# A change to a kernel

A Trainium2 kernel in raw Bass. Each change is traced through the code before it is run; then its result is given, and at the end why.

## The inputs

From the reference program:

~~~python
D_MODEL = 1024
BATCH = 1
SEQ = 256
DEPTH = 2
CHUNK = 64
N_A_LAYERS = DEPTH // 2
N_B_LAYERS = DEPTH - N_A_LAYERS
EPS = 1e-6
MA_HEADS = 8
MA_QK = 64
MA_V = D_MODEL // MA_HEADS
MA_CONV = 4
MA_QK_COLS = 2 * MA_HEADS * MA_QK
MA_PROJ = MA_QK_COLS + 2 * D_MODEL + 2 * MA_HEADS
SB_HEADS = 16
SB_DIM = D_MODEL // SB_HEADS
SB_BLOCK = 128
PEER_HEADS = 8
PEER_NKEYS = 128
PEER_EXPERTS = PEER_NKEYS * PEER_NKEYS
PEER_QDIM = 256
PEER_TOPK = 16
PEER_BLOCK = 128
N_EVEN = (DEPTH + 1) // 2
N_ODD = DEPTH // 2
DIFF_HEADS = 4
DIFF_QK_DIM = 64
DIFF_V_DIM = 2 * DIFF_QK_DIM
ATTN_Q_BLOCK = 128
MOBA_HEADS = 4
MOBA_HEAD_DIM = 128
MOBA_BLOCK = 256
MOBA_TOPK = 3
MOBA_Q_CHUNK = 64
DIFF_QK_W = DIFF_HEADS * 2 * DIFF_QK_DIM
DIFF_V_W = DIFF_HEADS * DIFF_V_DIM
MOBA_W = MOBA_HEADS * MOBA_HEAD_DIM
HY_IN_W = 2 * DIFF_QK_W + DIFF_V_W + 3 * MOBA_W
HY_MIX_W = DIFF_V_W + MOBA_W
GLA_HEADS = 4
GLA_K_W = D_MODEL // 2
GLA_V_W = D_MODEL
GLA_DK = GLA_K_W // GLA_HEADS
LN_EPS = 1e-5
def setup_inputs(seed=0):
    out = dict(first_inputs(seed))
    for name, value in second_inputs(seed + 1).items():
        if name != "x":
            out[name + "_2"] = value
    return out
def setup_inputs(seed=0):
    import zlib
    import numpy as np
    out = dict(_drawn_inputs(seed))
    spreads = {}
    factors = {'ada_b': 3.009,
     'norm_mix_g': 5.918,
     'norm_ffn_g': 4.028,
     'ma_hnorm_g': 7.322,
     'kv_ada_b': 8.0,
     'kv_norm_g': 7.892,
     'k_norm_g': 8.0,
     'sb_q_norm_g': 8.0,
     'diff_lambda_2': 2.998,
     'diff_subln_2': 30.19,
     'gla_b_gate_2': 8.0,
     'gla_norm_2': 26.594}
    for name, (base, spread) in spreads.items():
        noise = np.random.default_rng([zlib.crc32(name.encode()), seed]).standard_normal(out[name].shape)
        drawn = base * np.exp(spread * noise) if base else spread * noise
        out[name] = jnp.asarray(drawn.astype(out[name].dtype))
    for name, factor in factors.items():
        out[name] = (out[name] * factor).astype(out[name].dtype)
    return out
~~~

## The kernel

This version passes the check below. Parts that the changes do not touch are left out, as marked.

~~~python
import math
import numpy as np
import concourse.bass as bass
from concourse import mybir
from concourse.alu_op_type import AluOpType as ALU
from contextlib import ExitStack
D = 1024
T = 256
TB = T // 128
RING = 4
SPLITS = 3
EPS = 1e-6
# ... lines 13 to 22 left out
FIRST = {}
POS, ADA_POS, KINDS, BOUNDS = [], [], [], []
for _name, _pattern, _n in SEGMENTS:
    FIRST[_name] = len(POS)
# ... lines 27 to 30 left out
ADA_ROWS = len(ADA_POS) // 8
SPLIT_TURNS = (0, 1, 2, 4, 5, 6, 7, 8)
NORMS = {"mix0": (0, 0, 1), "ffn0": (1, 3, 4), "kv": (2, 8, 9), "mix1": (3, 6, 7), "ffn1": (4, 11, 12)}
LN_TURNS = {6: 0, 7: 1, 8: 2}
# ... lines 35 to 49 left out
def build(nc, io, out):
# ... lines 51 to 57 left out
    with ctx:
        def sem(name):
            return ctx.enter_context(nc.semaphore(name))
        def sbuf(name, shape, dtype=fp32):
            return ctx.enter_context(nc.sbuf_tensor(name, shape, dtype))
        ring = sbuf("weight_ring", [128, RING, D])
        x = sbuf("x", [128, TB, D])
        ident = sbuf("ident", [128, 128])
        iota = sbuf("iota", [128, 128])
        stat = sbuf("stat", [128, 256])
        wsplit = sbuf("weight_split", [128, SPLITS, 2, D], fp32r)
        hTsplit = sbuf("hT_split", [128, 2, 8, T], fp32r)
        hidden = sbuf("hidden_split", [128, 3, 2, T], fp32r)
        mods = sbuf("mods", [128, ADA_ROWS, 8])
# ... lines 72 to 79 stand in the diff
        tok = arena[:, 3 * D:5 * D].rearrange("p (a n) -> p a n", a=TB)
        COMMON = 5 * D
        normed_low = arena[:, 0:2 * D].rearrange("p (c t) -> p c t", t=T)
        normed_tok = arena[:, 3 * D:5 * D].rearrange("p (c t) -> p c t", t=T)
        HIGH, REST = 0, 1
# ... lines 85 to 107 left out
        after_dve = Chain(dve, "dve_step_done")
# ... lines 109 to 114 left out
        mods_in = sem("mods_in")
# ... lines 116 to 134 left out
        turned = sem("turned")
        turned_out = sem("turned_out")
        high_ready = sem("weight_high_ready")
        split_ready = sem("weight_split_ready")
        x_split_ready = sem("hT_split_ready")
# ... lines 140 to 146 left out
        def passes(out_, stationary, moving, start, stop):
            order = ((HIGH, HIGH), (HIGH, REST), (REST, HIGH))
            for n, (s_part, m_part) in enumerate(order):
                mm = pe.matmul(out_, stationary(s_part), moving(m_part), start=start and n == 0, stop=stop and n == 2,
                               skip_group_check=True)
            return mm
        def refilled(eng, n):
            pos = POS[n - 1] + RING
            eng.wait_ge(tile_full[slot(pos)], full(pos))
        def high(n, i=0, step=1):
            d = stride(POS, n, step, 2) if not isinstance(i, int) else 0
            act.wait_ge(tile_full[slot(POS[n])], i * (16 * d // RING) + full(POS[n]))
            if n >= SPLITS:
                act.wait_ge(tiles_used, i * step + (n - SPLITS + 1))
            act.activation(wsplit[:, n % SPLITS, HIGH, :], ring[:, slot(POS[n]), :], ACT.Copy).then_inc(high_ready, 1)
# ... lines 162 to 164 left out
        def rest(eng, n, i=0, step=1):
            eng.wait_ge(high_ready, i * step + (n + 1))
            w = wsplit[:, n % SPLITS]
            eng.tensor_tensor(w[:, REST, :], ring[:, slot(POS[n]), :], w[:, HIGH, :].bitcast(fp32), ALU.subtract).then_inc(split_ready, 1)
        def rests_pool(n0, count):
            if n0:
                pool.wait_ge(split_ready, n0)
                refilled(pool, n0)
# ... lines 173 to 180 stand in the diff
                    pe.wait_ge(split_ready, n0 + c + 1)
                w = wsplit[:, (n0 + c) % SPLITS]
                for b in range(TB) if tb is None else (tb,):
                    for half in range(2):
                        mm = passes(ps[:, bank + 2 * b + half, :], lambda part: rows_of(part, c)[:, b * 128:(b + 1) * 128],
                                    lambda part: w[:, part, half * 512:(half + 1) * 512], c == 0, c == 7)
# ... lines 187 to 202 left out
        def lin_cols(n, dst, i=0, step=1, turn=None, split=None):
            pe.wait_ge(split_ready, i * step + (n + 1))
# ... lines 205 to 211 left out
        def gate_w(part):
            return hidden[:, 0, part, 0:128].rearrange("p (c g) -> p c g", c=8)
        def gate_w_act(src):
            act.activation(gate_w(HIGH), src, ACT.Copy).then_inc(gate_w_high, 1)
        def gate_w_dve(n, src):
            dve.wait_ge(gate_w_high, n + 1)
            dve.tensor_tensor(gate_w(REST), src, gate_w(HIGH).bitcast(fp32), ALU.subtract).then_inc(gate_w_ready, 1)
# ... lines 219 to 226 stand in the diff
        def turn_pe(n, src):
            for g in range(4):
                tb, cg = divmod(g, 2)
                if cg == 0 and n in X_TURNS:
                    pe.wait_ge(x_ready if tb else x_half, X_TURNS[n])
                elif cg == 0:
                    pe.wait_ge(src_ready, src_count(n) + tb + 1)
                if g == 0 and n >= 1:
                    pe.wait_ge(turned_out, 4 * n)
                for q in range(4):
# ... lines 237 to 254 stand in the diff
            for g in range(4):
                tb, cg = divmod(g, 2)
                if cg == 0:
                    hold_pe(between if tb else ahead, bank if tb else ahead_bank)
                if cg == 0 and n in X_TURNS:
                    pe.wait_ge(x_ready if tb else x_half, X_TURNS[n])
                elif cg == 0 and n != 3:
                    pe.wait_ge(src_ready, src_count(n) + tb + 1)
                if g == 0 and n >= 1:
                    pe.wait_ge(turned_out, 4 * n)
                for q in range(4):
                    c = 4 * cg + q
# ... lines 267 to 297 stand in the diff
        var = stat[:, 2:4]
        std = stat[:, 4:6]
        rstd = stat[:, 6:8]
        def sqrt_table_act():
            act.activation(stat[:, 8:9], ident[:, 0:1], ACT.Sqrt)
        def rms_act(k, n0=None):
# ... lines 304 to 307 left out
            def root(tb):
                act.wait_ge(rms_var, 2 * k + tb + 1)
                act.activation(std[:, tb:tb + 1], var[:, tb:tb + 1], ACT.Sqrt).then_inc(rms_std, 1)
# ... lines 311 to 330 left out
        def rows_done(k, tb, done_tiles):
            if tb:
                dve.wait_ge(tiles_used, done_tiles)
# ... lines 334 to 340 left out
        def residual_dve(k, gate_k, gate, done_tiles, n0, rms=None, bank=0):
# ... lines 342 to 347 left out
            rows_done(k, 1, done_tiles)
            after_dve(gated_dve(1, gate, bank))
            if rms is not None:
                rms_var_dve(rms, 0)
            add_dve(1)
            if rms is not None:
# ... lines 354 to 368 stand in the diff
            rows_done(4 + k, tb, done_tiles)
            y = ps[:, bank + 2 * tb:bank + 2 * tb + 2, :].rearrange("p a b -> p (a b)")
# ... lines 371 to 377 left out
            after_dve(dve.reciprocal(rstd[:, tb:tb + 1], std[:, tb:tb + 1]))
        def ln_unit_dve(k, tb):
# ... lines 380 to 393 stand in the diff
            dve.wait_ge(rows_in, 16 * 2 * (k + 1))
# ... lines 395 to 424 left out
        def mod_sum_pe(row, acc, bank, i=0):
# ... lines 426 to 431 left out
        def mod_out_dve(row, bank, i=0):
# ... lines 433 to 435 left out
        def scale_dve(norm):
            k, _, scale = NORMS[norm]
# ... lines 438 to 440 left out
        def gate_spread_pe(k, bank):
            row = GATE_ROW[k]
            pe.wait_ge(mod_ready, row + 1)
            for c in range(8):
                mm = pe.matmul(ps[:, bank + c // 4, (c % 4) * 128:(c % 4 + 1) * 128], mods[:, row, c:c + 1].broadcast_to([128, 128]), ident[:],
                               start=True, stop=True)
            mm.then_inc(gate_spread, 1)
        def gate_act(k, bank, dst):
            act.wait_ge(gate_spread, k + 1)
            act.activation(dst, ps[:, bank:bank + 2, :].rearrange("p a b -> p (a b)"), ACT.Copy).then_inc(gate_ready, 1)
# ... lines 451 to 453 left out
        def dense_pe(n0, n, jbefore, turn_n):
# ... lines 455 to 476 left out
            def turn(i, first):
# ... lines 478 to 516 left out
        def dense_dve(n0, n, jbefore, pbefore, factor):
# ... lines 518 to 532 left out
            def step(j, p1, p2, i, wait, ps_=None):
# ... lines 534 to 554 left out
        ml_wg, ml_bif, ml_conv_w = ml(8, 16), ml(2, parts=8), ml(8, 4)
# ... lines 556 to 558 left out
        ml_i, ml_f, ml_lnf, ml_F, ml_u, ml_M, ml_sum, ml_nm = (ml(T, parts=8) for _ in range(8))
# ... lines 560 to 569 left out
        ml_par, ml_gates, ml_fabs, ml_exp, ml_ln, ml_M_r, ml_msum, ml_nm_ready, ml_M_out, ml_M_in = (sem("mlstm_" + s) for s in (
# ... lines 571 to 578 left out
        ML_T = FIRST["mlstm"]
        ML_O = FIRST["mlstm_out"]
        QK_BANK = (4, 5, 0, 1, 2, 3, 4, 5)
        def mlstm_pool():
# ... lines 583 to 585 left out
            for dst, src in ((ml_wg, io["ml_wg"]), (ml_bif, io["ml_bif"]), (ml_conv_w, io["ml_conv_w"]), (ml_mask, io["ml_mask"]),
                             (ml_sel, io["ml_sel"]), (ml_pick, io["ml_pick"]), (ml_hnorm, io["ml_hnorm"])):
                pool.dma_start(dst, src).then_inc(ml_par, 16)
            rests_pool(ML_T, 3)
            pool.wait_ge(ml_M_r, 1)
            pool.dma_start(ml_rows.rearrange("(h t) -> h t", t=T), ml_M).then_inc(ml_M_out, 16)
            for n in range(ML_T + 3, ML_T + 5):
# ... lines 593 to 605 stand in the diff
                for c in range(8):
                    chunk_split(0, c)
                    mm = passes(ps[0:8, 6 + g, 0:T], lambda part: gate_w(part)[:, c, 8 * g:8 * g + 8], lambda part: hTsplit[:, part, c, :],
                                c == 0, c == 7)
            mm.then_inc(ml_gates, 1)
            for c in range(8):
                if c >= 6:
                    pe.wait_ge(ml_conv, c - 5)
                lin_cols(ML_T + c, ps[:, QK_BANK[c], 0:T])
            pe.wait_ge(ml_conv, 6)
            def scores(h):
# ... lines 617 to 688 left out
        def mlstm_act():
# ... lines 690 to 703 left out
            def silu(c):
# ... lines 705 to 708 left out
                else:
                    act.wait_ge(ml_ones_set, 1)
                    for odd in range(2):
                        p = slice(64 * odd, 64 * odd + 64)
                        step = act.activation(ml_keys[p, 2 * (c - 4) + odd, :], y[p], ACT.Silu)
# ... lines 714 to 726 left out
            def decay(h):
# ... lines 728 to 730 left out
                for at, src, lo, tb in ((0, ml_arg, 0, 0), (128, ml_Mb, 128, 0), (T, ml_arg, 128, 1)):
                    step = act.activation(ml_e[:, h % 2, at:at + 128], src[:, h, lo:lo + 128], ACT.Exp, scale=-1.0, bias=ml_cols[:, tb, h:h + 1])
# ... lines 733 to 750 left out
            for h in range(8):
# ... lines 752 to 757 left out
                act.activation(ml_th[:, h % 2], ps[:, 6 + h % 2, 0:T], ACT.Tanh, scale=0.5).then_inc(ml_th_r, 1)
# ... lines 759 to 773 left out
        def mlstm_dve():
# ... lines 775 to 783 left out
            dve.wait_ge(mods_in, 16 * 3)
# ... lines 785 to 787 left out
            norm_turn_dve(0, normed_low)
            dve.wait_ge(ml_par, 16 * 7)
            gate_w_dve(0, ml_wg)
            dve.wait_ge(ml_gates, 1)
            dve.wait_ge(ml_ones_set, 3)
            after_dve(dve.tensor_scalar(ml_i, ps[0:8, 6, 0:T], ml_bif[:, 0:1], None, ALU.add))
            after_dve(dve.tensor_scalar(ml_f, ps[0:8, 7, 0:T], ml_bif[:, 1:2], None, ALU.add))
            dve.scalar_tensor_tensor(out=ml_lnf, in0=ml_f, scalar=-1.0, in1=ml_f, op0=ALU.mult, op1=ALU.max).then_inc(ml_fabs, 1)
            after_dve(dve.tensor_scalar(ml_hnorm, ml_hnorm, 0.5, None, ALU.mult))
            dve.wait_ge(ml_ln, 1)
            after_dve(dve.scalar_tensor_tensor(out=ml_f, in0=ml_f, scalar=0.0, in1=ml_lnf, op0=ALU.min, op1=ALU.subtract))
            after_dve(dve.tensor_tensor_scan(ml_F, ml_one, ml_f, 0.0, ALU.mult, ALU.add))
            after_dve(dve.tensor_tensor(ml_u, ml_i, ml_F, ALU.subtract))
# ... lines 801 to 803 left out
            for c in range(8):
                dve.wait_ge(ml_tap, c + 1)
                y, raw = ml_y[:, c % 2, :], ps[:, QK_BANK[c], 0:T]
                for tap in range(1, 4):
                    last = dve.scalar_tensor_tensor(out=y[:, tap:T], in0=raw[:, 0:T - tap], scalar=ml_conv_w[:, c, 3 - tap:4 - tap],
                                                    in1=y[:, tap:T], op0=ALU.mult, op1=ALU.add)
# ... lines 810 to 819 stand in the diff
                dve.wait_ge(ml_sc, h + 1)
                dve.wait_ge(ml_e_r, h + 1)
# ... lines 822 to 850 left out
            def out_rest(h):
                dve.wait_ge(ml_xh, h + 1)
                dve.tensor_tensor(mlstm_out(REST, h), ml_x[:, h % 2], mlstm_out(HIGH, h).bitcast(fp32), ALU.subtract).then_inc(ml_out, 1)
            def two_out(h):
                out(h)
                out(h + 1)
# ... lines 857 to 862 stand in the diff
            weigh(0)
            rest(dve, ML_T + 16)
            for a in (24, 25):
                ada_dve(a, ml_acc[:, 1])
            rest(dve, ML_T + 17)
# ... lines 868 to 915 left out
        STEP, ACT_J = 4, 2
# ... lines 917 to 1113 left out
        def peer_dve(l, turn):
# ... lines 1115 to 1187 left out
            def places_i(q):
                if q >= 2:
                    dve.wait_ge(pr_built, STEPS * l + q - 1)
                for a in range(STEP):
                    t = STEP * q + a
                    step = dve.tensor_scalar(pr_ohi[:, q % 2, a, :], iota[:], pr_cols[:, 0, t:t + 1], pr_cols[:, 2, t:t + 1], ALU.is_equal, ALU.mult)
# ... lines 1194 to 1255 left out
        sb_gate = sb(D)
# ... lines 1257 to 1262 left out
        def sb_params_pool():
            pool.wait_ge(x_ready, 2)
            for dst, src in ((sb_pairs, io["sb_pairs"]), (sb_mask, io["sb_mask"]), (sb_g, io["sb_gains"])):
                pool.dma_start(dst, src).then_inc(sb_par, 16)
            pool.memset(sb_f, 1.0).then_inc(sb_ones, 1)
        def sb_pe():
# ... lines 1269 to 1274 left out
            def q_sums(c):
# ... lines 1276 to 1278 left out
                for tb in range(TB):
                    at = 16 * tb + 2 * c
                    mm = pe.matmul(ps[:, 2, at:at + 2], sb_sq[:, c % 2, tb * 128:(tb + 1) * 128], sb_head, start=True, stop=True)
                mm.then_inc(sb_sums, 1)
            for c in range(8):
                if c >= 2:
                    pe.wait_ge(sb_raw, c - 1)
                lin_cols(SB_T + c, ps[:, c % 2, 0:T], turn=None if c else 2)
# ... lines 1287 to 1298 stand in the diff
            for c in range(8):
                if c >= 2:
                    pe.wait_ge(sb_q_r, c - 1)
                lin_cols(FIRST["sb_q"] + c, ps[:, c % 2, 0:T], split=None if c else sb_hq)
# ... lines 1303 to 1345 left out
        def sb_act():
# ... lines 1347 to 1355 left out
            def k_std(c):
# ... lines 1357 to 1359 left out
                act.activation(sb_std[:, c % 2], ps[:, 2 + c % 2, 0:T], ACT.Sqrt, bias=sb_gg[:, 1:2]).then_inc(sb_std_r, 1)
            sqrt_table_act()
            act.wait_ge(sb_gg_r, 1)
            for c in range(8):
                act.wait_ge(tiles_used, SB_T + c + 1)
                square(c, c % 2)
                act.activation(sb_kT[:, c, :], ps[:, c % 2, 0:T], ACT.Copy).then_inc(sb_raw, 1)
# ... lines 1367 to 1376 stand in the diff
            for c in range(6):
                more_high()
            act.wait_ge(tiles_used, FIRST["sb_v"] + 8)
            for tb in range(TB):
                rows_ = ps[:, 4 + 2 * tb:6 + 2 * tb, :].rearrange("p a (c h d) -> p (a c) h d", h=2, d=64)
                for odd in range(2):
                    step = act.activation(sb_v[:, tb, :, odd, 64 * odd:64 * odd + 64], rows_[:, :, odd, :], ACT.Copy)
                step.then_inc(sb_v_r, 1)
            for c in range(8):
                act.wait_ge(tiles_used, FIRST["sb_q"] + c + 1)
                square(8 + c, c % 2)
                act.activation(sb_qT[:, c, :], ps[:, c % 2, 0:T], ACT.Copy).then_inc(sb_q_r, 1)
# ... lines 1389 to 1394 left out
            def rests(h):
# ... lines 1396 to 1398 left out
                for tb in range(TB):
                    lo, hi = (0, 128) if tb == 0 else (128, 384)
                    step = act.activation(sb_f[:, h % 2, lo + tb:hi + tb], ps[:, 3 - h % 2, lo:hi], ACT.Sigmoid, scale=sb_rq[:, 1, 16 * tb + h:16 * tb + h + 1])
                step.then_inc(sb_f_r, 1)
            def turned_out_(h):
# ... lines 1404 to 1406 left out
                act.activation(sb_aT[:, h % 2], ps[:, 6 + h % 2, 0:384], ACT.Copy).then_inc(sb_t_r, 1)
# ... lines 1408 to 1420 left out
        def sb_dve():
# ... lines 1422 to 1426 left out
            for c in range(8):
# ... lines 1428 to 1431 left out
                for odd in range(2):
                    p = slice(64 * odd, 64 * odd + 64)
                    step = dve.scalar_tensor_tensor(out=sb_keys[p, 2 * c + odd, :], in0=sb_kT[p, c, :], scalar=sb_gg[p, 0:1], in1=r[p], op0=ALU.mult, op1=ALU.mult)
# ... lines 1435 to 1443 left out
            for odd in range(2):
                step = dve.memset(sb_v[:, :, :, odd, 64 - 64 * odd:128 - 64 * odd].rearrange("p a c d -> p (a c) d"), 0.0)
# ... lines 1446 to 1485 left out
        HY_T = FIRST["hy"]
# ... lines 1487 to 1617 left out
        SPREAD_AT = ((2, 0), (2, T), (3, 0), (2, 0))
        def hy_act():
# ... lines 1620 to 1629 left out
            def soft(u):
                kind, h, n = UNITS[u]
                scale = 64 ** -0.5 if kind == "d" else 128 ** -0.5
# ... lines 1633 to 1662 left out
            def root(j, n):
                act.wait_ge(ml_var_r, 2 + j + n)
                act.activation(hy_stat[:, 1, 2 * j:2 * j + 2 * n], hy_stat[:, 0, 2 * j:2 * j + 2 * n], ACT.Sqrt).then_inc(ml_std_r, 1)
# ... lines 1666 to 1670 left out
            for tb in range(TB):
                act.activation(hy_v[:, tb], ps[:, 2 * tb:2 * tb + 2, :].rearrange("p a b -> p (a b)"), ACT.Copy).then_inc(hy_vr, 1)
# ... lines 1673 to 1693 left out
            high(HY_O + 5)
            root(3, 1)
            scaled_high(2)
            outs(7)
# ... lines 1698 to 1704 stand in the diff
            after_dve(dve.memset(hy_dk, 0.0))
            dve.wait_ge(hy_par, 16 * 5)
# ... lines 1707 to 1713 left out
            def rotated(u):
# ... lines 1715 to 1717 left out
                first = dve.tensor_tensor(hy_t[:, 0], hy_x[:, u % 2], cos, ALU.mult)
# ... lines 1719 to 1732 left out
            def maxima(u):
                kind, h, n = UNITS[u]
                scale = 64 ** -0.5 if kind == "d" else 128 ** -0.5
# ... lines 1736 to 1768 left out
            def variance(j):
                bank, at = ((7, 0), (7, 0), (3, 384), (1, 0))[j]
# ... lines 1771 to 1775 left out
            def scaled(j):
                bank, at = SPREAD_AT[j]
# ... lines 1778 to 1819 left out
            unscaled_rest(7)
# ... lines 1821 to 1827 stand in the diff
            else:
                pool.wait_ge(x_ready, 4)
            for r, name in enumerate(("ln_mix_g", "ln_mix_b") if k % 2 == 0 else ("ln_ffn_g", "ln_ffn_b")):
                pool.dma_start(dst[:, r, :], io[name][k // 2, :].partition_broadcast(128)).then_inc(rows_in, 16)
        def mlp_pe(n, turn):
# ... lines 1833 to 1850 stand in the diff
        gl_low = gl(T, parts=16)
# ... lines 1852 to 1857 stand in the diff
        gl_p = gl(2, 4, 128)
        gl_sq = gl(4, 2 * T)
        gl_stat = gl(3, 8)
        (gl_par, gl_one_set, gl_low_d, gl_low_r, gl_gd, gl_abs, gl_ln, gl_cols, gl_vr, gl_dec, gl_zeroed, gl_e, gl_qk_r, gl_att, gl_masked, gl_off, gl_p_r,
# ... lines 1862 to 1865 left out
        GL_T = FIRST["gla"]
# ... lines 1867 to 1873 left out
        def gla_zero_pool():
            for lvl in range(GLA_LEVELS):
                for n, dst in enumerate((gl_qd, gl_kd)[:2 if lvl < GLA_LEVELS - 1 else 1]):
                    pool.wait_ge(tiles_used, FIRST["mlp0"] + 6 + 6 * lvl + 3 * n)
                    pool.memset(dst[:, lvl], 0.0).then_inc(gl_zeroed, 1)
        def gla_pool():
            pool.memset(gl_one, 1.0).then_inc(gl_one_set, 1)
            for dst, src in ((gl_wl, io["gla_low"]), (gl_wu, io["gla_up"]), (gl_bg, io["gla_bg"]), (gl_mask, io["gla_mask"]),
                             (gl_norm, io["gla_norm"])):
                pool.dma_start(dst, src).then_inc(gl_par, 16)
        def gla_pe():
            norm_turn_pe(7, x)
            pe.wait_ge(gl_par, 16 * 5)
            pe.wait_ge(gate_w_ready, 2)
            for c in range(8):
                chunk_split(7, c)
                mm = passes(ps[0:16, 6, 0:T], lambda part: gate_w(part)[:, c, :], lambda part: hTsplit[:, part, c, :], c == 0, c == 7)
            mm.then_inc(gl_low_d, 1)
            def gates(c):
                if c == 0:
                    pe.wait_ge(gl_low_r, 1)
                    for h in range(4):
                        mm = pe.matmul(ps[:, 6 + h // 2, T * (h % 2):T * (h % 2) + T], gl_wu[:, h * 128:(h + 1) * 128], gl_low, start=True, stop=True)
# ... lines 1897 to 1909 left out
            def scores(h):
# ... lines 1911 to 1919 left out
                for n in range(GLA_LEVELS):
# ... lines 1921 to 1923 left out
                    for b in range(2):
                        at = 256 * (n % 2) + 128 * b
# ... lines 1926 to 1938 left out
            def sums(h):
# ... lines 1940 to 1944 left out
                for tb in range(TB):
                    for a in range(2):
                        at = T * a + 128 * tb
                        mm = pe.matmul(ps[:, 4, T + 2 * h + tb:T + 2 * h + tb + 1], gl_sq[:, h, at:at + 128], ones_col, start=a == 0, stop=a == 1)
                mm.then_inc(ml_ss, 1)
            def spread(h):
                pe.wait_ge(gl_rs_r, max(h, 1))
                bank, at = (7, T * h) if h < 2 else (5 + h % 2, 0)
# ... lines 1953 to 1975 left out
            def beside_out(c):
# ... lines 1977 to 1982 left out
                    sums(3)
# ... lines 1984 to 1993 stand in the diff
            highs_act(GL_T + 3, 1)
            act.wait_ge(gl_abs, 1)
            after_act(act.activation(gl_l, gl_l, ACT.Exp, scale=-1.0))
            act.activation(gl_l, gl_l, ACT.Ln, bias=1.0).then_inc(gl_ln, 1)
            highs_act(GL_T + 4, 4)
            def decay(lvl):
# ... lines 2000 to 2004 left out
                act.activation(second, second, ACT.Exp, scale=1.0 / 16).then_inc(gl_e, 1)
            def col_out(c):
                act.wait_ge(tiles_used, GL_C + c + 1)
                if c < 4:
                    dst, scale = gl_r[:, c], 1.0
                elif c % 2 == 0:
                    dst, scale = gl_q[:, (c - 4) // 2], 128 ** -0.5
                else:
                    dst, scale = gl_k[:, (c - 4) // 2], 1.0
                act.activation(dst, ps[:, 4 + c % 2, 0:T], ACT.Copy, scale=scale).then_inc(gl_cols, 1)
# ... lines 2015 to 2019 left out
            act.wait_ge(tiles_used, GL_T + 8)
            for tb in range(TB):
                act.activation(gl_v[:, tb], ps[:, 2 * tb:2 * tb + 2, :].rearrange("p a b -> p (a b)"), ACT.Copy).then_inc(gl_vr, 1)
# ... lines 2023 to 2040 left out
            def root(h, n):
                act.wait_ge(ml_var_r, 6 + max(h, 1))
                act.activation(gl_stat[:, 1, 2 * h:2 * h + 2 * n], gl_stat[:, 0, 2 * h:2 * h + 2 * n], ACT.Sqrt).then_inc(ml_std_r, 1)
            def out_high(h):
                act.wait_ge(ml_x_r, 12 + h + 1)
                for c in (2 * h, 2 * h + 1):
                    if c == 3:
                        act.wait_ge(tiles_used, GL_O)
                    act.activation(mlstm_out(HIGH, c), gl_r[:, c], ACT.Copy).then_inc(ml_xh, 1)
# ... lines 2050 to 2066 left out
            high(GL_O + 4)
            root(2, 1)
            out_high(2)
            high(GL_O + 5)
            root(3, 1)
# ... lines 2072 to 2082 stand in the diff
            g, l = gla_flat(gl_g), gla_flat(gl_l)
            for h in range(4):
# ... lines 2085 to 2095 left out
            def differences(lvl):
# ... lines 2097 to 2103 left out
                dve.tensor_tensor(gla_halves(lvl, gl_qd[:, lvl])[1], b2, edge, ALU.subtract).then_inc(gl_dec, 1)
            def decayed(pair, lvl):
                at = slice(2 * T * pair, 2 * T * pair + 2 * T)
# ... lines 2107 to 2166 left out
            def out(h):
                bank, at = (7, T * h) if h < 2 else (5 + h % 2, 0)
# ... lines 2169 to 2174 left out
            def out_rest(h):
                for c in (2 * h, 2 * h + 1):
                    dve.wait_ge(ml_xh, 16 + c + 1)
                    dve.tensor_tensor(mlstm_out(REST, c), gl_r[:, c], mlstm_out(HIGH, c).bitcast(fp32), ALU.subtract).then_inc(ml_out, 1)
# ... lines 2179 to 2205 left out
            variance(3, 1)
            rstd(3, 1)
# ... lines 2208 to 2214 stand in the diff
            eng.dma_start(x[:], io["x"]).then_inc(x_in, 16)
            eng.dma_start(c_col, io["c"]).then_inc(c_in, 16)
            for s in range(RING):
                eng.dma_start(ring[:, s, :], io["stream"][s]).then_inc(tile_full[s], 16)
            def refill(pos, i, s_step, a_step, step):
                if KINDS[pos] == "s":
                    eng.wait_ge(split_ready, i * s_step + (POS.index(pos) + 1))
                else:
                    eng.wait_ge(ada_used, i * a_step + (ADA_POS.index(pos) + 1))
                src = io["stream"][pos + RING] if isinstance(i, int) else \
                    io["stream"][bass.ds(i * step + (pos + RING), 1), :, :].rearrange("a p n -> p (a n)")
                eng.dma_start(ring[:, slot(pos), :], src).then_inc(tile_full[slot(pos)], 16)
# ... lines 2227 to 2241 left out
        def _(eng):
            eng.memset(ones_col, 1.0).then_inc(ones_set, 1)
            eng.dma_start(ident[:], io["ident"]).then_inc(consts_in, 16)
            eng.dma_start(iota[:], io["iota"]).then_inc(consts_in, 16)
            eng.dma_start(mods[:], io["mods"]).then_inc(mods_in, 16)
# ... lines 2247 to 2393 left out
def kernel(**inputs):
# ... lines 2395 to 2398 left out
    io = {k: nc.dram_tensor("in_" + k, v.shape, mybir.dt.float32, kind="ExternalInput").ap() for k, v in arrays.items()}
# ... lines 2400 to 2403 left out
~~~

## The check

Each version is built for the chip and then run in the instruction-level simulator with its race detector on. The run must end, and the outputs must be finite and agree with the reference within bounds. A version can fail by a data race, a semaphore race, a deadlock, NaN or inf, wrong values, a read of memory that it has not written, or a refusal by the build. The simulator fills memory that was never written with NaN and refuses most reads of bytes that still belong to an earlier tile.

## Change 1, to the kernel above

~~~diff
--- before.py
+++ after.py
@@ -72,8 +72,7 @@
         gains = sbuf("gains", [128, len(NORMS), 8])
         ln_cols = sbuf("ln_columns", [128, 2 * len(LN_TURNS), 8])
         ROUTE, EDGE = T * 128, T * 128 + 768 + D
-        arena_r = sbuf("arena", [128, EDGE], fp32r)
-        arena = arena_r[:].bitcast(fp32)
+        arena = sbuf("arena", [128, EDGE])
         ps = ctx.enter_context(nc.psum_tensor("ps", [128, 8, 512], fp32))
         edge_a, edge_b = arena[:, ROUTE:ROUTE + 768], arena[:, ROUTE + 768:EDGE]
         rows = arena[:, 0:3 * D].rearrange("p (r n) -> p r n", r=3)
@@ -173,8 +172,8 @@
             for n in range(n0, n0 + count):
                 rest(pool, n)
         def chunk_split(turn, c):
-            if turn is not None and c % 4 == 0:
-                pe.wait_ge(x_split_ready, 4 * SPLIT_TURNS.index(turn) + 3 + c // 4)
+            if turn is not None and c in (0, 4, 6):
+                pe.wait_ge(x_split_ready, 4 * SPLIT_TURNS.index(turn) + {0: 2, 4: 3, 6: 4}[c])
         def lin_rows(n0, bank, turn=None, tail=False, split=None, split0=0, between=None, rows_of=lambda part, c: hTsplit[:, part, c, :]):
             def tile(c, tb):
                 if tb in (None, 0):
@@ -219,8 +218,8 @@
         X_TURNS = {5: 4, 6: 5, 7: 6, 8: 7}
         def src_count(n):
             return 2 * (n - sum(m < n for m in (3, *X_TURNS)))
-        HOLDS = {0: (0, 2, 0, 30, 2), 1: (28, 2, 0, 28, 2), 2: (28, 5, 0, 28, 0), 4: (28, 5, 0, 28, 0), 6: (28, 1, 10, 28, 1),
-                 7: (28, 7, 10, 28, 0), 8: (28, 6, 10, 28, 0)}
+        HOLDS = {1: (28, 2, 4, 14, 2), 2: (28, 5, 4, 14, 0), 4: (28, 5, 4, 14, 0), 6: (0, 1, 26, 14, 1),
+                 7: (0, 7, 26, 14, 0), 8: (0, 6, 26, 14, 0)}
         def hold_pe(times, bank):
             for _ in range(times):
                 pe.transpose(ps[:, bank, 0:128], ident[:], ident[:])
@@ -237,18 +236,32 @@
                     c = 4 * cg + q
                     mm = pe.transpose(ps[:, 4 + g, q * 128:(q + 1) * 128], src[:, tb, c * 128:(c + 1) * 128], ident[:])
                 mm.then_inc(turned, 1)
-        def turn_act(n, dst=hTsplit[:, HIGH]):
-            for g in range(4):
-                tb, cg = divmod(g, 2)
-                act.wait_ge(turned, 4 * n + g + 1)
-                act.activation(dst[:, 4 * cg:4 * cg + 4, tb * 128:(tb + 1) * 128],
-                               ps[:, 4 + g, :].rearrange("p (q t) -> p q t", q=4), ACT.Copy).then_inc(turned_out, 1)
+        def turned_half(tb):
+            return ps[:, 4 + 2 * tb, :].rearrange("p (q t) -> p q t", q=4)
+        def turned_pair(m):
+            return ps[:, 5:8:2, 256 * m:256 * m + 256].rearrange("p b (c t) -> p c b t", c=2)
+        def half_of(v, tb):
+            return v[:, 0:4, tb * 128:(tb + 1) * 128]
+        def pair_of(v, m):
+            return v[:, 4 + 2 * m:6 + 2 * m, :]
+        def by_blocks(v):
+            return v.rearrange("p c (b t) -> p c b t", b=2)
+        def turn_act(n):
+            high = hTsplit[:, HIGH]
+            for tb in range(TB):
+                act.wait_ge(turned, 4 * n + 2 * tb + 1)
+                act.activation(half_of(high, tb), turned_half(tb), ACT.Copy).then_inc(turned_out, 1)
+            act.wait_ge(turned, 4 * n + 4)
+            for m in range(2):
+                act.activation(by_blocks(pair_of(high, m)), turned_pair(m), ACT.Copy).then_inc(turned_out, 1)
         def turn_rest_dve(n):
-            for g in range(4):
-                tb, cg = divmod(g, 2)
-                part = lambda k: hTsplit[:, k, 4 * cg:4 * cg + 4, tb * 128:(tb + 1) * 128]
-                dve.wait_ge(turned_out, 4 * n + g + 1)
-                dve.tensor_tensor(part(REST), ps[:, 4 + g, :].rearrange("p (q t) -> p q t", q=4), part(HIGH).bitcast(fp32),
+            high, low = (hTsplit[:, k] for k in (HIGH, REST))
+            for tb in range(TB):
+                dve.wait_ge(turned_out, 4 * n + tb + 1)
+                dve.tensor_tensor(half_of(low, tb), turned_half(tb), half_of(high, tb).bitcast(fp32), ALU.subtract).then_inc(x_split_ready, 1)
+            for m in range(2):
+                dve.wait_ge(turned_out, 4 * n + 3 + m)
+                dve.tensor_tensor(by_blocks(pair_of(low, m)), turned_pair(m), by_blocks(pair_of(high, m)).bitcast(fp32),
                                   ALU.subtract).then_inc(x_split_ready, 1)
         def norm_turn_pe(n, src=tok):
             ahead, ahead_bank, between, behind, bank = HOLDS.get(n, (0,) * 5)
@@ -267,31 +280,48 @@
                     mm = pe.transpose(ps[:, 4 + g, q * 128:(q + 1) * 128], src[:, tb, c * 128:(c + 1) * 128], ident[:])
                 mm.then_inc(turned, 1)
             hold_pe(behind, bank)
-        def norm_turn_act(n, scale, bias, normed):
-            for g in range(4):
-                tb, cg = divmod(g, 2)
-                act.wait_ge(turned, 4 * n + g + 1)
-                for q in range(4):
-                    c = 4 * cg + q
-                    step = act.activation(normed[:, c, tb * 128:(tb + 1) * 128], ps[:, 4 + g, q * 128:(q + 1) * 128], ACT.Identity,
-                                          scale=scale[:, c:c + 1], bias=bias[:, c:c + 1])
-                step.then_inc(turned_out, 1)
+        def half_out_act(n, tb, scale, bias, normed):
+            act.wait_ge(turned, 4 * n + 2 * tb + 1)
+            for c in range(4):
+                step = act.activation(normed[:, c, tb * 128:(tb + 1) * 128], turned_half(tb)[:, c], ACT.Identity, scale=scale[:, c:c + 1], bias=bias[:, c:c + 1])
+            step.then_inc(turned_out, 1)
+        def pairs_out_act(n, scale, bias, normed):
+            act.wait_ge(turned, 4 * n + 4)
+            for c in range(4, 8):
+                step = act.activation(normed[:, c].rearrange("p (b t) -> p b t", b=2), ps[:, 5:8:2, 128 * (c - 4):128 * (c - 4) + 128], ACT.Identity,
+                                      scale=scale[:, c:c + 1], bias=bias[:, c:c + 1])
+                if c % 2:
+                    step.then_inc(turned_out, 1)
         def modulated_turn_act(n, norm, scaled, normed=normed_low):
             k, shift, _ = NORMS[norm]
             act.wait_ge(scale_ready, scaled)
-            norm_turn_act(n, gains[:, k], mods[:, shift], normed)
-        def ln_turn_act(n, normed):
-            k = LN_TURNS[n]
-            act.wait_ge(mods_in, 16 * 3)
-            norm_turn_act(n, ln_cols[:, 2 * k], ln_cols[:, 2 * k + 1], normed)
+            for tb in range(TB):
+                half_out_act(n, tb, gains[:, k], mods[:, shift], normed)
+            pairs_out_act(n, gains[:, k], mods[:, shift], normed)
+        def half_high_dve(n, tb, normed):
+            dve.wait_ge(turned_out, 4 * n + tb + 1)
+            after_dve(dve.tensor_copy(half_of(hTsplit[:, HIGH], tb), half_of(normed, tb)))
+        def half_rest_dve(n, tb, normed):
+            high, low = (half_of(hTsplit[:, k], tb) for k in (HIGH, REST))
+            dve.tensor_tensor(low, half_of(normed, tb), high.bitcast(fp32), ALU.subtract).then_inc(x_split_ready, 1)
+        def pairs_split_dve(n, normed):
+            for m in range(2):
+                high, low = (pair_of(hTsplit[:, k], m) for k in (HIGH, REST))
+                dve.wait_ge(turned_out, 4 * n + 3 + m)
+                after_dve(dve.tensor_copy(high, pair_of(normed, m)))
+                dve.tensor_tensor(low, pair_of(normed, m), high.bitcast(fp32), ALU.subtract).then_inc(x_split_ready, 1)
         def norm_turn_dve(n, normed):
-            for g in range(4):
-                tb, cg = divmod(g, 2)
-                part = lambda k: hTsplit[:, k, 4 * cg:4 * cg + 4, tb * 128:(tb + 1) * 128]
-                src = normed[:, 4 * cg:4 * cg + 4, tb * 128:(tb + 1) * 128]
-                dve.wait_ge(turned_out, 4 * n + g + 1)
-                after_dve(dve.tensor_copy(part(HIGH), src))
-                dve.tensor_tensor(part(REST), src, part(HIGH).bitcast(fp32), ALU.subtract).then_inc(x_split_ready, 1)
+            for tb in range(TB):
+                half_high_dve(n, tb, normed)
+                half_rest_dve(n, tb, normed)
+            pairs_split_dve(n, normed)
+        def ln_turn_dve(n, normed, n0):
+            half_rest_dve(n, 0, normed)
+            refilled(dve, n0)
+            rest(dve, n0)
+            half_high_dve(n, 1, normed)
+            half_rest_dve(n, 1, normed)
+            pairs_split_dve(n, normed)
         def turned_all(n):
             pe.wait_ge(turned_out, 4 * n + 4)
         ss = stat[:, 0:2]
@@ -354,15 +384,28 @@
                 rms_tok_dve(rms, 0)
                 rms_var_dve(rms, 1)
                 rms_tok_dve(rms, 1)
-        def ln_act(k, n0=None):
-            sqrt_table_act()
-            for tb in range(TB):
-                if n0 is not None:
-                    high(n0 + tb)
+        def ln_act(k, n0=None, turn=None, normed=None, beside=None):
+            def root(tb):
                 act.wait_ge(ln_var, 2 * k + tb + 1)
                 act.activation(std[:, tb:tb + 1], var[:, tb:tb + 1], ACT.Sqrt).then_inc(ln_std, 1)
-            if n0 is not None:
-                high(n0 + 2)
+            sqrt_table_act()
+            if turn is None:
+                for tb in range(TB):
+                    root(tb)
+                return
+            r = LN_TURNS[turn]
+            columns = ln_cols[:, 2 * r], ln_cols[:, 2 * r + 1]
+            high(n0)
+            root(0)
+            high(n0 + 1)
+            act.wait_ge(mods_in, 16 * 3)
+            half_out_act(turn, 0, *columns, normed)
+            high(n0 + 2)
+            root(1)
+            if beside is not None:
+                beside()
+            half_out_act(turn, 1, *columns, normed)
+            pairs_out_act(turn, *columns, normed)
         bn = stat[:, 16:40].rearrange("p (a b c) -> p a b c", a=2, b=2)
         agg = stat[:, 40:44].rearrange("p (a b) -> p a b", a=2)
         def ln_sum_dve(k, tb, done_tiles, bank=0):
@@ -380,14 +423,13 @@
             ln_rstd_dve(k, tb)
             dve.tensor_scalar(x[:, tb], x[:, tb], agg[:, tb, 0:1], rstd[:, tb:tb + 1], ALU.subtract,
                               ALU.mult).then_inc(x_ready if tb else x_half, 1)
-        def layer_norm_dve(k, done_tiles, n0, bank=0):
+        def layer_norm_dve(k, done_tiles, turn, normed, bank=0):
             ln_sum_dve(k, 0, done_tiles, bank)
             ln_var_dve(k, 0)
-            refilled(dve, n0)
-            rest(dve, n0)
+            ln_unit_dve(k, 0)
             ln_sum_dve(k, 1, done_tiles, bank)
-            ln_unit_dve(k, 0)
             ln_var_dve(k, 1)
+            half_high_dve(turn, 0, normed)
             ln_unit_dve(k, 1)
         def affine_dve(k, turn):
             dve.wait_ge(turned, 4 * turn + 4)
@@ -593,13 +635,14 @@
                 rest(pool, n)
             pool.wait_ge(ml_M_out, 16)
             pool.dma_start(ml_Mb.rearrange("p h t -> p (h t)"), ml_rows.partition_broadcast(128)).then_inc(ml_M_in, 16)
-            for n in range(ML_T + 5, ML_T + 8):
+            for n in range(ML_T + 5, ML_T + 10):
                 rest(pool, n)
         def mlstm_pe():
             pe.wait_ge(ones_set, 1)
             mod_sum_pe(0, ml_acc[:, 0], 0)
+            norm_turn_pe(0)
             mod_sum_pe(1, ml_acc[:, 1], 1)
-            norm_turn_pe(0)
+            hold_pe(24, 2)
             pe.wait_ge(ml_par, 16 * 7)
             pe.wait_ge(gate_w_ready, 1)
             for g in range(2):
@@ -810,10 +853,7 @@
                     if tap < 3:
                         after_dve(last)
                 last.then_inc(ml_conv, 1)
-            refilled(dve, ML_T + 8)
-            rest(dve, ML_T + 8)
             ada_dve(16, ml_acc[:, 0])
-            rest(dve, ML_T + 9)
             dve.wait_ge(ml_M_in, 16)
             dve.tensor_tensor(ml_arg, ml_Mb, ml_mask.unsqueeze(1).broadcast_to([128, 8, T]), ALU.add).then_inc(ml_arg_r, 1)
             def weigh(h):
@@ -857,6 +897,7 @@
                 out_rest(h)
                 out_rest(h + 1)
             ada_dve(17, ml_acc[:, 0])
+            refilled(dve, ML_T + 10)
             for c in range(2, 8):
                 rest(dve, ML_T + 8 + c)
                 ada_dve(16 + c, ml_acc[:, 0])
@@ -1287,12 +1328,13 @@
                 if c == 0:
                     norm_turn_pe(3)
                 elif c == 1:
-                    turned_all(3)
-                    gate_spread_pe(2, 4)
                     pe.wait_ge(sb_par, 16 * 3)
                     k_sums(0)
                 else:
                     k_sums(c - 1)
+                if c == 4:
+                    turned_all(3)
+                    gate_spread_pe(2, 4)
             pe.wait_ge(gate_ready, 3)
             lin_rows(FIRST["sb_v"], 4, between=lambda c: k_sums(7) if c == 0 else None)
             pe.wait_ge(sb_raw, 8)
@@ -1367,10 +1409,10 @@
                 more_high()
                 if c == 0:
                     modulated_turn_act(3, "mix1", 4, sb_normed)
-                if c == 1:
-                    gate_act(2, 4, sb_gate)
                 if c:
                     k_std(c - 1)
+                if c == 5:
+                    gate_act(2, 4, sb_gate)
             more_high()
             more_high()
             k_std(7)
@@ -1698,7 +1740,7 @@
             high(HY_O + 6)
             scaled_high(3)
             high(HY_O + 7)
-            ln_act(0, FIRST["mlp0"])
+            ln_act(0, FIRST["mlp0"], 6, normed_tok)
         def hy_dve():
             turn_rest_dve(5)
             rests_dve(HY_T)
@@ -1821,7 +1863,7 @@
             rstd(3, 1)
             scaled(3)
             out_rest(6, hy_o[:, 3])
-            layer_norm_dve(0, HY_T + 32, FIRST["mlp0"], bank=4)
+            layer_norm_dve(0, HY_T + 32, 6, normed_tok, bank=4)
         def ln_pool(k, dst):
             if k:
                 pool.wait_ge(x_affine, k)
@@ -1833,18 +1875,20 @@
             norm_turn_pe(turn, x)
             dense_pe(FIRST[f"mlp{n}"], 32, 256 + 32 * n, turn)
         def mlp_act(n, turn):
-            ln_turn_act(turn, normed_tok)
             dense_act(FIRST[f"mlp{n}"], 32, 256 + 32 * n, ACT.Relu)
-            ln_act(2 * n + 1, None if n else GL_T)
+            if n:
+                ln_act(3)
+            else:
+                ln_act(1, GL_T, 7, gl_normed, gla_gate_act)
         def mlp_dve(n, turn):
-            norm_turn_dve(turn, normed_tok)
+            ln_turn_dve(turn, normed_tok, FIRST[f"mlp{n}"])
             rests_dve(FIRST[f"mlp{n}"])
             affine_dve(2 * n, turn)
             dense_dve(FIRST[f"mlp{n}"], 32, 256 + 32 * n, 32 * n, lambda j, i: activated[:, j % 3, :])
             if n:
                 last_norm_dve(3, FIRST["mlp1"] + 64)
             else:
-                layer_norm_dve(1, FIRST["mlp0"] + 64, GL_T)
+                layer_norm_dve(1, FIRST["mlp0"] + 64, 7, gl_normed)
         gl = Place(2 * D, EDGE)
         gl_wl, gl_wu, gl_bg = gl(8, 16), gl(512, parts=16), gl(4)
         gl_mask, gl_norm = gl(GLA_LEVELS, 128), gl(2)
@@ -1852,6 +1896,7 @@
         gl_q, gl_k, gl_b, gl_one = gl(4, T), gl(4, T), gl(4, T), gl(T)
         gl_qd, gl_kd = gl(GLA_LEVELS, 4 * T), gl(GLA_LEVELS - 1, 4 * T)
         gl_v = gl(TB, D)
+        gl_normed = gl_v.rearrange("p a n -> p (a n)").rearrange("p (c t) -> p c t", t=T)
         gl_r = gl(8, T)
         gl_g, gl_l = gl(4, T), gl(4, T)
         gl_m = gl(GLA_LEVELS * T)
@@ -1984,10 +2029,10 @@
                 elif c == 3:
                     spread(3)
             lin_rows(GL_O, 0, None, True, split=ml_out, split0=16, between=beside_out, rows_of=mlstm_out)
-        def gla_act():
+        def gla_gate_act():
             act.wait_ge(gl_par, 16 * 5)
             gate_w_act(gl_wl)
-            ln_turn_act(7, gl_v.rearrange("p a n -> p (a n)").rearrange("p (c t) -> p c t", t=T))
+        def gla_act():
             act.wait_ge(gl_low_d, 1)
             act.activation(gl_low, ps[0:16, 6, 0:T], ACT.Copy).then_inc(gl_low_r, 1)
             act.activation(stat[:, 9:10], ident[:, 0:1], ACT.Exp)
@@ -2072,11 +2117,11 @@
             high(GL_O + 6)
             out_high(3)
             high(GL_O + 7)
-            ln_act(2, FIRST["mlp1"])
+            ln_act(2, FIRST["mlp1"], 8, normed_tok)
         def gla_dve():
             dve.wait_ge(gl_par, 16 * 5)
             gate_w_dve(1, gl_wl)
-            norm_turn_dve(7, gl_v.rearrange("p a n -> p (a n)").rearrange("p (c t) -> p c t", t=T))
+            ln_turn_dve(7, gl_normed, GL_T)
             rests_dve(GL_T)
             rest(dve, GL_T + 3)
             dve.wait_ge(gl_one_set, 1)
@@ -2208,7 +2253,7 @@
             out(3)
             out_rest(3)
             affine_dve(1, 7)
-            layer_norm_dve(2, GL_T + 32, FIRST["mlp1"])
+            layer_norm_dve(2, GL_T + 32, 8, normed_tok)
         block = ctx.enter_context(nc.Block())
         @block.sync
         def _(eng):
~~~

### Trace

1. Hunks in order.
- `arena`: was the fp32r tensor `arena_r` with a bitcast view, now a plain fp32 tensor; the name `arena_r` is gone.
- `chunk_split`: waits on `x_split_ready` at c = 0, 4, 6 for +2, +3, +4 (was c = 0, 4 for +3, +4).
- `HOLDS`: new counts of dummy transposes, entry 0 dropped, banks unchanged.
- `turn_act`, `turn_rest_dve`: four steps are now half 0 (bank 4), half 1 (bank 6), pair 0 and pair 1 (banks 5 and 7, columns 256m to 256m+256); semaphores `turned`, `turned_out`, `x_split_ready`.
- `half_out_act`, `pairs_out_act` and the DVE split helpers: same order for normed turns; `ln_turn_dve` holds `rest(dve, n0)`.
- `ln_act`: absorbs the turn evacuation.
- `layer_norm_dve`: loses `rest`, gains `half_high_dve(turn, 0, normed)`.
- mLSTM: rests ML_T+8 and +9 move to pool; `norm_turn_pe(0)` moves ahead of `mod_sum_pe(1)`; `hold_pe(24, 2)`; `refilled(dve, ML_T + 10)`.
- SB: `gate_spread_pe(2, 4)` moves to c == 4, `gate_act` to c == 5.
- Call sites, `gl_normed`, `gla_gate_act`.

2. `arena_r`. No printed line uses the name after the change. Whether a left-out line uses it, or feeds an arena slice to an fp32r matmul, cannot be seen; the printed fp32r operands (`wsplit`, `hTsplit`, `hidden`) are their own tensors.

3. `chunk_split` counts. DVE increments four times a turn: half 0 (chunks 0 to 3, tokens 0 to 127), half 1 (tokens 128 to 255), pair 0 (chunks 4, 5), pair 1 (chunks 6, 7). Chunk 0 needs +2, chunk 4 needs +3, chunk 6 needs +4. For turn 5, index 4: waits 18, 19, 20. These match the producers.

4. Data mapping. PE step g writes bank 4+g with tb, cg = divmod(g, 2): bank 4 is (0,0), 5 is (0,1), 6 is (1,0), 7 is (1,1). `turned_half(tb)` reads bank 4+2tb after `turned >= 4n+2tb+1`, that is +1 and +3. `ps[:, 5:8:2, 256m:...]` as "p c b t" gives chunk 4+2m+c, block b, the same as `by_blocks(pair_of(...))`. `pairs_out_act` increments at c = 5 and 7, so `turned_out` still rises by 4 a turn. Shapes and indices agree.

5. `turn_act` against `turn_rest_dve` on PSUM. ACT issues:
`act.activation(by_blocks(pair_of(high, m)), turned_pair(m), ACT.Copy).then_inc(turned_out, 1)` for m = 0, 1, with only `act.wait_ge(turned, 4 * n + 4)` in front.
DVE issues `dve.wait_ge(turned_out, 4 * n + 3 + m)` and then a `tensor_tensor` reading `turned_pair(m)`.
Turn 5 by hand (`hy_dve` calls `turn_rest_dve(5)`):
- ACT half 0 reads bank 4, count 21; DVE reads bank 4 after 21. ACT never returns to bank 4.
- ACT half 1 reads bank 6, count 22; DVE reads bank 6 after 22.
- ACT pair 0 reads banks 5 and 7, columns 0 to 255, count 23.
- ACT pair 1 reads banks 5 and 7, columns 256 to 511, count 24.
- DVE pair 0 is released at 23 and reads banks 5 and 7, columns 0 to 255, all 128 partitions.

Is ACT's pair 1 ordered against DVE's pair 0? DVE waits for 23 only, and ACT pair 1 waits on nothing from DVE. The earlier code gave each of the four steps its own bank, so the two engines never met. The Trainium skill, "PSUM — Partial Sum Buffer", states that any two different engines on one bank and quadrant at once raise a collision, a ScalarE read against a VectorE read included, and also at disjoint columns. Finding: two unordered accesses to banks 5 and 7. Both are reads, and how the race detector treats two reads of a bank the Trainium skill does not say.

6. Normed turns. There DVE reads `normed` in SBUF, not PSUM, so step 5 does not apply. ACT's half 0 reads bank 4 while PE writes banks 5 to 7; hold banks are 2, 0 or 1 for `between` and `behind`. The `ahead` counts on banks 1, 7, 6 are now 0; turns 2 and 4 keep 28 on bank 5 before their waits, with the surrounding lines left out.

7. Deadlock in the layer-norm path, turn 6, k = 0. DVE: sum 0, var 0, unit 0 (needs `ln_std`, gives `x_half`), sum 1, var 1, `half_high_dve` (needs `turned_out` 25), unit 1 (gives `x_ready`). ACT: high n0, root 0, high n0+1, `half_out_act` 0 (needs `turned` 25), high n0+2, root 1. PE reaches `norm_turn_pe(6, x)` after its output tiles and needs `x_half` for g = 0, given by unit 0. `high(n0+2)` waits `tiles_used >= n0`, met by earlier PE work. Its ring slot is that of tile n0−2, refilled after `split_ready >= n0−1`; it does not need `rest(n0)`. No cycle forms on the printed lines.

8. Early writes. `half_out_act(turn, 0)` writes `normed_tok` or `gl_normed` after `turned`, which PE raises after all its output matmuls, matmuls completing in program order. `half_high_dve` writes `hTsplit` HIGH behind the same chain. In `ln_turn_dve`, `half_rest_dve(n, 0)` reads that HIGH half, which `after_dve` already covered. Whether DVE's `ln_sum_dve(k, 1)` read of banks 6, 7 (bank = 4) precedes PE's transposes: g = 2 waits `x_ready` from unit 1, later on DVE; g = 0, 1 write banks 4, 5, read by sum 0 before `x_half`. Ordered.

9. `split_ready` order. `rest(dve, n0)` still follows `refilled(dve, n0)` and precedes `rests_dve`. In mLSTM pool now gives ML_T+5 to +9; DVE's `refilled(dve, ML_T + 10)` waits for the refill that itself waits `split_ready >= ML_T+10`, so DVE's increments follow pool's. Pool's tile +9 needs `high(ML_T+9)`, which waits `tiles_used >= ML_T+7`; the QK tiles supply that without pool's later work.

10. mLSTM PE order. Turn 0's transposes no longer stand behind row 1; ACT's evacuation waits `scale_ready`, and `mod_sum_pe(1)` waits on no `turned_out` in printed lines. Its body is left out. `hold_pe(24, 2)` writes bank 2, unused until QK chunk 4.

11. SB gate. Spread at c == 4 into banks 4, 5 after `turned_all(3)`; ACT reads it at c == 5 after `gate_spread >= 3`. PE's `lin_cols` at c = 5 waits `sb_raw >= 4`, given at ACT c = 3. `pe.wait_ge(gate_ready, 3)` guards the reuse of bank 4 by `lin_rows`. Closed.

12. `gla_gate_act` runs inside `ln_act(1, ...)` and waits `gl_par >= 80`; where pool issues `gla_pool` is left out. It writes `hidden[:, 0]` after ACT has seen `turned` for turn 7, behind PE's dense matmuls.

13. Weighing. Counts, layouts and wait chains close on the printed lines. The one open fault is step 5: ACT's pair 1 and DVE's pair 0 touch banks 5 and 7 with no order on any schedule, and the skill counts that as a collision. The forecast is a PSUM bank conflict at turn 5, with a pass the main alternative should read-against-read go unflagged.

Verdict before the run: it fails with a data race (chance of passing: 35 in 100).

### Result

The version failed with a data race.

~~~text
PsumBankConflict: PSUM bank conflict (core 0): DVE READ(ps) and the earlier Activation READ(ps) both use PSUM bank 5, partitions 0-31, and nothing orders them: the earlier instruction is Activation instruction #2118 and engine DVE is only synchronized with Activation instructions through #2117.
Prior Instruction I-23140 : ACT Activation out=[dt.float32r@hT_split_set+1536:[[4096, 128], [1, 512]]] in=[dt.float32@ps_set+2816:[[4096, 128], [128, 2], [1024, 2], [1, 128]], 0, 1, 0] func=ActivationFunctionType.Copy  update:S[turned_out]++1
Current Instruction I-29328 : DVE TensorTensor wait:S[turned_out]>=23 out=[dt.float32r@hT_split_set+3072:[[4096, 128], [1, 512]]] in=[dt.float32@ps_set+2560:[[4096, 128], [128, 2], [1024, 2], [1, 128]], dt.float32@hT_split_set+1024:[[4096, 128], [1, 512]]] op=AluOpType.subtract  update:S[hT_split_ready]++1
~~~

## Trying a fix

Step 5 found this fault. Activation #2118 is `turn_act`'s pair 1 (`ps` offset 2816); the DVE `tensor_tensor` with `turned_out` >= 23 is turn 5's pair 0 (offset 2560). DVE must start both pair reads after count 24. `pairs_split_dve` reads SBUF and needs no change.

~~~diff
--- before.py
+++ after.py
@@ -260,6 +260,6 @@
                 dve.wait_ge(turned_out, 4 * n + tb + 1)
                 dve.tensor_tensor(half_of(low, tb), turned_half(tb), half_of(high, tb).bitcast(fp32), ALU.subtract).then_inc(x_split_ready, 1)
+            dve.wait_ge(turned_out, 4 * n + 4)
             for m in range(2):
-                dve.wait_ge(turned_out, 4 * n + 3 + m)
                 dve.tensor_tensor(by_blocks(pair_of(low, m)), turned_pair(m), by_blocks(pair_of(high, m)).bitcast(fp32),
                                   ALU.subtract).then_inc(x_split_ready, 1)
~~~

Count 4n+4 is reached only when ACT's pair 1 has finished, so neither DVE pair read meets an ACT read in banks 5 and 7. ACT's pairs wait only for `turned`, so the longer wait closes no cycle, and `x_split_ready` still rises by four. The main risk is a hidden second fault: the earlier release of chunk 0, or the dummy transposes' banks beside left-out readers. The printed bank uses look ordered, which makes a pass likely. Chance of passing: 76 in 100.

The patched version passed the check.

The run confirms that no unordered pair of accesses is left on banks 5 and 7; it was not made on a chip. The patch cures the fault. It gives up one overlap, DVE's pair 0 beside ACT's pair 1; pair 1 already waited for 24. "DVE must start both pair reads after count 24" is too strong: an ACT wait on `x_split_ready` before pair 1 would order them the other way.

## Why change 1 failed

The rule that decides the case comes from the Trainium skill, "PSUM — Partial Sum Buffer": two engines may not use one bank and quadrant at once, read against read and disjoint columns included. In the original kernel each of the four steps had its own bank, `4 + g`, so the same stepwise waits were enough.

By that page a chip would be harmed too: overlapping reads end with status 1004 and mostly return wrong data (not run).

The trace in hindsight. Step 5 decided it, with the count of 23 that releases DVE too early.

The message settles the doubt in steps 5 and 13: the detector flags two unordered reads of one bank. Step 2's doubt about `arena_r` is settled too, since the patched version built and passed.

Several steps rested on left-out lines: step 6 (the holds on bank 5), step 7 (the ring slot of tile n0+2, which depends on `POS`, and PE's place before turn 6), step 10 (the body of `mod_sum_pe`) and step 12 (where `gla_pool` is issued). The trace named no second fault, and the run of the patched version showed none.

To carry over. When a change regroups a PSUM evacuation that ScalarE and VectorE both read step by step, list the banks of each step and check that the step released to one engine shares no bank and quadrant with any step of the other engine that no wait orders against it. Disjoint columns and read-only access do not keep the two apart.
